# Memory key/value projection stage: interleaving the output-projection weight splits with the memory weight chunks

A Trainium2 kernel in raw Bass, reviewed for correctness before it was run.

## The reference

~~~python
import functools
import jax, jax.numpy as jnp
from jax import lax
import numpy as np
D_MODEL = 1024
BATCH = 1
SEQ = 2048
DEPTH = 2
DEC_BATCH = 8
DEC_SEQ = 1
PAST_LEN = 8192
PAGE_SIZE = 128
N_A = DEPTH // 2
N_B = DEPTH - N_A
HEAD_DIM = 128
D_CONV = D_MODEL
CONV_W = 3
DIL_CONFIGS = ((128, 1), (512, 4), (2048, 16))
N_GROUPS = len(DIL_CONFIGS)
DIL_HEADS = 4
D_DIL = DIL_HEADS * HEAD_DIM
MEM_LEN = 256
MEM_HEADS = 4
D_MEM = MEM_HEADS * HEAD_DIM
BAND_BLOCK = 128
EPS = 1e-6
NEG = -1e30
D_IN_A = 4 * D_CONV + 2 * D_MEM
D_IN_B = N_GROUPS * D_DIL + D_DIL + 2 * D_MEM
D_KV = N_GROUPS * 2 * D_DIL
kernel_name = "yoco_shortconv_dilated_swa_memxattn_step"
def rms_norm(x, g):
    xf = x.astype(jnp.float32)
    y = xf * lax.rsqrt(jnp.mean(xf * xf, axis=-1, keepdims=True) + EPS) * g.astype(jnp.float32)
    return y.astype(x.dtype)
def mem_kv_proj(mem, norm_g, w, k_norm_g):
    b, m, _ = mem.shape
    kv = (rms_norm(mem, norm_g) @ w).reshape(b, m, 2, MEM_HEADS, HEAD_DIM)
    k = rms_norm(kv[:, :, 0], k_norm_g)
    return jnp.stack([k, kv[:, :, 1]], axis=2)
def mem_attend(q, mem_kv):
    s = jnp.einsum('bthe,bmhe->bhtm', q, mem_kv[:, :, 0], preferred_element_type=jnp.float32)
    p = jax.nn.softmax(s, axis=-1)
    return jnp.einsum('bhtm,bmhe->bthe', p, mem_kv[:, :, 1].astype(jnp.float32)).astype(q.dtype)
def shared_kv(x, kv_norm_g, w_kv, k_norm_g):
    b, t, _ = x.shape
    kv = (rms_norm(x, kv_norm_g) @ w_kv).reshape(b, t, N_GROUPS, 2, DIL_HEADS, HEAD_DIM)
    k = rms_norm(kv[:, :, :, 0], k_norm_g[:, None, :])
    return k, kv[:, :, :, 1]
def band_attend(q, k, v, d, nw):
    b, s_len, h, e = q.shape
    span = d * BAND_BLOCK
    s_pad = -(-s_len // span) * span
    n = s_pad // d
    nb = n // BAND_BLOCK
    def to_res(a):
        a = jnp.pad(a, ((0, 0), (0, s_pad - s_len), (0, 0), (0, 0)))
        a = a.reshape(b, n, d, h, e).transpose(0, 2, 1, 3, 4)
        return a.reshape(b, d, nb, BAND_BLOCK, h, e)
    def with_prev(a):
        prev = jnp.pad(a, ((0, 0), (0, 0), (1, 0), (0, 0), (0, 0), (0, 0)))[:, :, :-1]
        return jnp.concatenate([prev, a], axis=3)
    qb = to_res(q)
    kk = with_prev(to_res(k))
    vv = with_prev(to_res(v))
    s = jnp.einsum('brnqhe,brnkhe->brnhqk', qb, kk, preferred_element_type=jnp.float32)
    qi = jnp.arange(BAND_BLOCK)[:, None]
    kj = jnp.arange(2 * BAND_BLOCK)[None, :]
    rel = qi + BAND_BLOCK - kj
    valid = (rel >= 0) & (rel <= nw)
    has_prev = (jnp.arange(nb)[:, None, None] > 0) | (kj >= BAND_BLOCK)[None]
    valid = valid[None] & has_prev
    s = jnp.where(valid[None, None, :, None], s, NEG)
    m = jnp.max(s, axis=-1, keepdims=True)
    p = jnp.exp(s - m)
    l = jnp.sum(p, axis=-1, keepdims=True)
    o = jnp.einsum('brnhqk,brnkhe->brnqhe', p / l, vv.astype(jnp.float32)).astype(q.dtype)
    lse = (m + jnp.log(l))[..., 0]
    o = o.reshape(b, d, n, h, e).transpose(0, 2, 1, 3, 4).reshape(b, s_pad, h, e)[:, :s_len]
    lse = lse.transpose(0, 1, 2, 4, 3).reshape(b, d, n, h).transpose(0, 2, 1, 3)
    lse = lse.reshape(b, s_pad, h)[:, :s_len]
    return o, lse
def strided_gather_attend(q, kk, vv, d, nw):
    t_len = q.shape[1]
    l_len = kk.shape[1] - t_len
    rows = l_len + jnp.arange(t_len)[:, None] - d * jnp.arange(nw + 1)[None, :]
    valid = rows >= 0
    idx = jnp.maximum(rows, 0)
    kg = kk[:, idx]
    vg = vv[:, idx]
    s = jnp.einsum('bthe,btshe->bhts', q, kg, preferred_element_type=jnp.float32)
    s = jnp.where(valid[None, None], s, NEG)
    m = jnp.max(s, axis=-1, keepdims=True)
    p = jnp.exp(s - m)
    l = jnp.sum(p, axis=-1, keepdims=True)
    o = jnp.einsum('bhts,btshe->bthe', p / l, vg.astype(jnp.float32)).astype(q.dtype)
    lse = (m + jnp.log(l))[..., 0].transpose(0, 2, 1)
    return o, lse
def combine_groups(outs, lses):
    o = jnp.stack(outs, axis=2).astype(jnp.float32)
    w = jax.nn.softmax(jnp.stack(lses, axis=2), axis=2)
    return jnp.sum(o * w[..., None], axis=2).astype(outs[0].dtype)
def dilated_prompt(q, k, v):
    outs, lses = [], []
    for g, (win, d) in enumerate(DIL_CONFIGS):
        o, lse = band_attend(q[:, :, g], k[:, :, g], v[:, :, g], d, win // d)
        outs.append(o)
        lses.append(lse)
    return combine_groups(outs, lses)
def dilated_sample(q, k_new, v_new, bufs):
    outs, lses = [], []
    for g, (win, d) in enumerate(DIL_CONFIGS):
        kk = jnp.concatenate([bufs[g][:, :, 0], k_new[:, :, g]], axis=1)
        vv = jnp.concatenate([bufs[g][:, :, 1], v_new[:, :, g]], axis=1)
        o, lse = strided_gather_attend(q[:, :, g], kk, vv, d, win // d)
        outs.append(o)
        lses.append(lse)
    return combine_groups(outs, lses)
def conv_layer(x, conv_state, mem_kv, norm_g, w_in, conv_w, mem_q_g, w_out):
    b, t, _ = x.shape
    z = rms_norm(x, norm_g) @ w_in
    hh, c, bg, g, mq, mg = jnp.split(
        z, [D_CONV, 2 * D_CONV, 3 * D_CONV, 4 * D_CONV, 4 * D_CONV + D_MEM], axis=-1)
    u = c * hh
    ext = jnp.concatenate([conv_state, u], axis=1)
    y = sum(conv_w[j] * ext[:, j:j + t] for j in range(CONV_W))
    conv_out = jax.nn.silu(g) * bg * y
    q = rms_norm(mq.reshape(b, t, MEM_HEADS, HEAD_DIM), mem_q_g) * (HEAD_DIM ** -0.5)
    mem_out = mem_attend(q, mem_kv).reshape(b, t, D_MEM) * jax.nn.silu(mg)
    out = jnp.concatenate([conv_out, mem_out], axis=-1) @ w_out
    return x + out, ext[:, -(CONV_W - 1):]
def dil_layer(x, dil_fn, mem_kv, norm_g, w_in, q_norm_g, mem_q_g, w_out):
    b, t, _ = x.shape
    z = rms_norm(x, norm_g) @ w_in
    qd, gd, mq, mg = jnp.split(
        z, [N_GROUPS * D_DIL, (N_GROUPS + 1) * D_DIL, (N_GROUPS + 1) * D_DIL + D_MEM], axis=-1)
    qd = rms_norm(qd.reshape(b, t, N_GROUPS, DIL_HEADS, HEAD_DIM), q_norm_g[:, None, :]) * (HEAD_DIM ** -0.5)
    dil_out = dil_fn(qd).reshape(b, t, D_DIL) * jax.nn.silu(gd)
    q = rms_norm(mq.reshape(b, t, MEM_HEADS, HEAD_DIM), mem_q_g) * (HEAD_DIM ** -0.5)
    mem_out = mem_attend(q, mem_kv).reshape(b, t, D_MEM) * jax.nn.silu(mg)
    out = jnp.concatenate([dil_out, mem_out], axis=-1) @ w_out
    return x + out
def setup_inputs(seed: int = 0) -> dict:
    key = jax.random.key(seed)
    ks = jax.random.split(key, 24)
    f32 = jnp.float32
    def nrm(k, shape, scale=1.0):
        return jax.random.normal(k, shape, f32) * scale
    def gain(k, shape):
        return 1.0 + 0.1 * jax.random.normal(k, shape, f32)
    win = [min(w, PAST_LEN) for w, _ in DIL_CONFIGS]
    return {
        "x_prompt": nrm(ks[0], (BATCH, SEQ, D_MODEL)),
        "x_sample": nrm(ks[1], (DEC_BATCH, DEC_SEQ, D_MODEL)),
        "cache_mem_kv": nrm(ks[2], (DEPTH, DEC_BATCH, MEM_LEN, 2, MEM_HEADS, HEAD_DIM)),
        "state_conv": nrm(ks[3], (N_A, DEC_BATCH, CONV_W - 1, D_CONV)),
        "cache_dil0_kv": nrm(ks[4], (DEC_BATCH, win[0], 2, DIL_HEADS, HEAD_DIM)),
        "cache_dil1_kv": nrm(ks[5], (DEC_BATCH, win[1], 2, DIL_HEADS, HEAD_DIM)),
        "cache_dil2_kv": nrm(ks[6], (DEC_BATCH, win[2], 2, DIL_HEADS, HEAD_DIM)),
        "mem_prompt": nrm(ks[7], (BATCH, MEM_LEN, D_MODEL)),
        "norm_a": gain(ks[8], (N_A, D_MODEL)),
        "w_in_a": nrm(ks[9], (N_A, D_MODEL, D_IN_A), D_MODEL ** -0.5),
        "conv_w_a": nrm(ks[10], (N_A, CONV_W, D_CONV), CONV_W ** -0.5),
        "w_out_a": nrm(ks[11], (N_A, D_CONV + D_MEM, D_MODEL), (D_CONV + D_MEM) ** -0.5),
        "norm_b": gain(ks[12], (N_B, D_MODEL)),
        "w_in_b": nrm(ks[13], (N_B, D_MODEL, D_IN_B), D_MODEL ** -0.5),
        "q_norm_b": gain(ks[14], (N_B, N_GROUPS, HEAD_DIM)),
        "w_out_b": nrm(ks[15], (N_B, D_DIL + D_MEM, D_MODEL), (D_DIL + D_MEM) ** -0.5),
        "kv_norm": gain(ks[16], (D_MODEL,)),
        "w_kv": nrm(ks[17], (D_MODEL, D_KV), D_MODEL ** -0.5),
        "k_norm_dil": gain(ks[18], (N_GROUPS, HEAD_DIM)),
        "mem_norm": gain(ks[19], (DEPTH, D_MODEL)),
        "w_mem_kv": nrm(ks[20], (DEPTH, D_MODEL, 2 * D_MEM), D_MODEL ** -0.5),
        "mem_k_norm": gain(ks[21], (DEPTH, HEAD_DIM)),
        "mem_q_norm": gain(ks[22], (DEPTH, HEAD_DIM)),
    }
def reference(x_prompt, x_sample, cache_mem_kv, state_conv, cache_dil0_kv, cache_dil1_kv,
              cache_dil2_kv, mem_prompt, norm_a, w_in_a, conv_w_a, w_out_a, norm_b, w_in_b,
              q_norm_b, w_out_b, kv_norm, w_kv, k_norm_dil, mem_norm, w_mem_kv, mem_k_norm,
              mem_q_norm):
    mem_kv_p = jnp.stack([mem_kv_proj(mem_prompt, mem_norm[l], w_mem_kv[l], mem_k_norm[l])
                          for l in range(DEPTH)])
    xp, xs = x_prompt, x_sample
    s_len = x_prompt.shape[1]
    conv_p, conv_s = [], []
    dil_p_state, dil_s_state = [], []
    dil_p_fn = dil_s_fn = None
    for l in range(DEPTH):
        if l < N_A:
            a = l
            zero_state = jnp.zeros((xp.shape[0], CONV_W - 1, D_CONV), xp.dtype)
            xp, cp = conv_layer(xp, zero_state, mem_kv_p[l], norm_a[a], w_in_a[a], conv_w_a[a],
                                mem_q_norm[l], w_out_a[a])
            xs, cs = conv_layer(xs, state_conv[a], cache_mem_kv[l], norm_a[a], w_in_a[a],
                                conv_w_a[a], mem_q_norm[l], w_out_a[a])
            conv_p.append(cp)
            conv_s.append(cs)
        else:
            if l == N_A:
                kp, vp = shared_kv(xp, kv_norm, w_kv, k_norm_dil)
                ks_, vs_ = shared_kv(xs, kv_norm, w_kv, k_norm_dil)
                dil_p_fn = functools.partial(dilated_prompt, k=kp, v=vp)
                dil_s_fn = functools.partial(dilated_sample, k_new=ks_, v_new=vs_,
                                             bufs=(cache_dil0_kv, cache_dil1_kv, cache_dil2_kv))
                for g, (win, _) in enumerate(DIL_CONFIGS):
                    keep = min(win, s_len)
                    dil_p_state.append(jnp.stack([kp[:, -keep:, g], vp[:, -keep:, g]], axis=2))
                    dil_s_state.append(jnp.stack([ks_[:, :, g], vs_[:, :, g]], axis=2))
            bl = l - N_A
            xp = dil_layer(xp, dil_p_fn, mem_kv_p[l], norm_b[bl], w_in_b[bl], q_norm_b[bl],
                           mem_q_norm[l], w_out_b[bl])
            xs = dil_layer(xs, dil_s_fn, cache_mem_kv[l], norm_b[bl], w_in_b[bl], q_norm_b[bl],
                           mem_q_norm[l], w_out_b[bl])
    conv_prompt = jnp.stack(conv_p)
    conv_sample = jnp.stack(conv_s)
    return (xp, xs, mem_kv_p, conv_prompt, conv_sample,
            dil_p_state[0], dil_p_state[1], dil_p_state[2],
            dil_s_state[0], dil_s_state[1], dil_s_state[2])
_drawn_inputs = setup_inputs
def setup_inputs(seed=0):
    import zlib
    import numpy as np
    out = dict(_drawn_inputs(seed))
    spreads = {}
    factors = {'cache_dil0_kv': 3.062,
     'cache_dil1_kv': 2.984,
     'cache_dil2_kv': 3.062,
     'norm_b': 7.015,
     'q_norm_b': 8.0,
     'mem_q_norm': 8.0}
    for name, (base, spread) in spreads.items():
        noise = np.random.default_rng([zlib.crc32(name.encode()), seed]).standard_normal(out[name].shape)
        drawn = base * np.exp(spread * noise) if base else spread * noise
        out[name] = __import__('jax').numpy.asarray(drawn.astype(out[name].dtype))
    for name, factor in factors.items():
        out[name] = (out[name] * factor).astype(out[name].dtype)
    return out
~~~

## The kernel before

This version passed the check below.

Parts that the change does not touch are left out, as marked.

~~~python
from contextlib import ExitStack
import concourse.bass as bass
import numpy as np
from concourse import mybir
F32 = mybir.dt.float32
F32R = mybir.dt.float32r
ACT = mybir.ActivationFunctionType
ALU = mybir.AluOpType
AX = mybir.AxisListType
P = 128
D = 1024
KD = D // P
T = 2048
NT = T // P
S = 8
TS = T + S
HD = 128
H = 4
C = H * HD
MEM = 256
MT = MEM // P
TB = 4
NW = TB * C // T * 512
EPS = 1e-6
NEG = -1e30
SCALE = HD ** -0.5
DIL = ((128, 1), (512, 4), (2048, 16))
OW = C + 2 * H
NCONV = KD
# ... lines 30 to 38 left out
class Core:
    def __init__(self, nc, ctx, io):
        self.nc, self.ctx, self.io = nc, ctx, io
        self.ps = ctx.enter_context(nc.psum_tensor("ps", [P, 8, 512], F32))
        self.ident = ctx.enter_context(nc.sbuf_tensor("ident", [P, P], F32))
    def sems(self, stack, tag, names):
        sems = [self.nc.alloc_semaphore(f"{tag}_{n}") for n in names.split()]
# ... lines 46 to 48 left out
    def sb(self, stack, name, shape, dt=F32):
        return stack.enter_context(self.nc.sbuf_tensor(name, shape, dt))
def setup_stage(core, gains):
    nc = core.nc
    with ExitStack() as st:
# ... lines 54 to 63 left out
        def _(sp):
            sp.dma_start(gains[:, :], core.io["gain_cols"]).then_inc(loaded, 16)
            sp.wait_ge(loaded, 16)
def split_weight_chunk_act(act, raw, w_hi, gain):
    return act.activation(w_hi, raw, ACT.Copy, scale=gain)
def split_weight_chunk_dve(dve, raw, w_hi, w_lo, gain):
    return dve.scalar_tensor_tensor(out=w_lo, in0=raw, scalar=gain, in1=w_hi,
                                    op0=ALU.mult, op1=ALU.subtract)
# ... lines 72 to 75 left out
def prep_stage(core, tag, x, x_s, xt_hi, xt_lo, w_src, w_hi, w_lo, gain):
    nc, ps, ident = core.nc, core.ps, core.ident
    U = 4
    with ExitStack() as st:
# ... lines 80 to 95 left out
        def _(sp):
            for k in range(4):
                sp.dma_start(raw[:, k, :], w_src[k * P:(k + 1) * P, :]).then_inc(raw_in[k], 16)
            def load(q, u, first):
                if not first:
                    sp.wait_ge(scaled, q * U + (u - U + 1))
                sp.dma_start(xb[:, u, :], x[ds(q * (U * P) + u * P, P), :]).then_inc(x_in[u], 16)
                if first:
                    sp.wait_ge(w_lo_done, u + 1)
                    sp.dma_start(raw[:, u, :], w_src[(4 + u) * P:(5 + u) * P, :]).then_inc(raw_in[u], 16)
            turns(sp, load)
            sp.wait_ge(scaled, NT - U + 1)
            sp.dma_start(xb[0:S, 0, :], x_s).then_inc(x_in[0], 16)
        @block.scalar
        def _(act):
# ... lines 111 to 125 left out
            def split(k):
                act.wait_ge(raw_in[k % 4], 16 * (k // 4 + 1))
                split_weight_chunk_act(act, raw[:, k % 4, :], w_hi[:, k, :], gain[:, k:k + 1]).then_inc(w_hi_done, 1)
            def step(q, u, first):
                square(q, u, first)
# ... lines 131 to 143 left out
        def _(dve):
            def scale(q, u, first, n=P):
                u2 = u % 2
                dve.wait_ge(rooted, q * U + (u + 1))
# ... lines 148 to 157 left out
            def split(k):
                dve.wait_ge(w_hi_done, k + 1)
                split_weight_chunk_dve(dve, raw[:, k % 4, :], w_hi[:, k, :], w_lo[:, k, :],
                                       gain[:, k:k + 1]).then_inc(w_lo_done, 1)
            def step(q, u, first):
                scale(q, u, first)
# ... lines 164 to 174 left out
            low(NT // U, 0, S)
            dve.wait_ge(w_lo_done, KD)
        @block.tensor
        def _(pe):
# ... lines 179 to 190 left out
def conv_stage(core, w_all, xt_hi, xt_lo, wh, wl, gain):
    nc, ps, io = core.nc, core.ps, core.io
    tail_s = io["tail_s"].rearrange("s (a c) -> s a c", a=2)
    OPS = 7
    BOPS = TB * OPS + 9
    BMUL = TB * 4 + 1
    W0, W1, W2, S0, S1 = range(5)
    with ExitStack() as st:
# ... lines 199 to 211 left out
        BOUT = 4 * 16
# ... lines 213 to 217 left out
        def _(sp):
            def body(q, first):
                for j in range(2):
# ... lines 221 to 223 left out
                    for k in range(KD):
                        if not (first and j == 0 and k < 2):
                            sp.wait_ge(w_lo_done, q * (2 * KD) + (j * KD + k - 1))
                        sp.dma_start(raw[:, k % 2, :],
                                     w_all[ds((q * 2 + (j + 1)) * D + k * P, P), :]).then_inc(raw_in[k % 2], 16)
# ... lines 229 to 252 left out
        def _(act):
            def split(q, j, k):
                act.wait_ge(raw_in[k % 2], q * (KD * 16) + (j * (KD // 2) + k // 2 + 1) * 16)
                split_weight_chunk_act(act, raw[:, k % 2, :], wh[1 - j][:, k, :], gain[:, k:k + 1]
                                       ).then_inc(w_hi_done, 1)
            def body(q, first):
                for j in range(2):
                    blk = q * 2 + j
                    begun = not (first and j == 0)
                    for b in range(TB):
                        slot = (j * (TB + 1) + b) % 2
                        step = blk * TB + b
                        u_new = u[:, b % 2, 2:514]
                        act.wait_ge(multiplied, blk * BMUL + b * 4 + 1)
                        if begun or b:
                            act.wait_ge(ops, blk * BOPS + b * OPS)
                        if b == 0 and begun:
                            act.wait_ge(block_out, blk * BOUT)
                        act.activation(u_new, ps[:, slot * 4, :], ACT.Copy).then_inc(c_copied, 1)
# ... lines 272 to 274 left out
                        if b == 0:
                            act.wait_ge(taps_in[j], q * 16 + 16)
                        act.activation(o[:, :], u_new, ACT.Copy, scale=taps[:, j, 2:3]).then_inc(tapped, 1)
                        act.wait_ge(multiplied, blk * BMUL + b * 4 + 3)
                        act.activation(t[:, :], ps[:, slot * 4 + 2, :], ACT.Sigmoid).then_inc(gated, 1)
                        split(q, j, 2 * b)
                        split(q, j, 2 * b + 1)
                    slot = (j * (TB + 1) + TB) % 2
                    act.wait_ge(multiplied, (blk + 1) * BMUL)
                    act.wait_ge(ops, blk * BOPS + TB * OPS)
                    act.activation(u_s, ps[0:S, slot * 4, 0:P], ACT.Copy).then_inc(c_copied, 1)
# ... lines 286 to 288 left out
        def _(dve):
            def split(q, j, k):
                dve.wait_ge(w_hi_done, q * (2 * KD) + (j * KD + k + 1))
                split_weight_chunk_dve(dve, raw[:, k % 2, :], wh[1 - j][:, k, :], wl[1 - j][:, k, :],
                                       gain[:, k:k + 1]).then_inc(w_lo_done, 1)
            def body(q, first):
                for j in range(2):
                    blk = q * 2 + j
                    for b in range(TB):
# ... lines 298 to 302 left out
                        if b == 0:
                            dve.memset(u[:, 0, 0:2], 0.0).then_inc(ops, 1)
                        else:
                            dve.tensor_copy(u[:, b % 2, 0:2], u[:, 1 - b % 2, 512:514]).then_inc(ops, 1)
                        dve.wait_ge(c_copied, blk * (TB + 1) + (b + 1))
                        dve.wait_ge(multiplied, blk * BMUL + b * 4 + 2)
                        dve.tensor_tensor(u_new, ps[:, slot * 4 + 1, :], u_new, ALU.mult).then_inc(ops, 1)
                        dve.wait_ge(tapped, blk * TB + (b + 1))
# ... lines 311 to 317 left out
                        dve.tensor_tensor(t[:, :], ps[:, slot * 4 + 2, :], t[:, :], ALU.mult).then_inc(ops, 1)
                        dve.wait_ge(multiplied, blk * BMUL + b * 4 + 4)
                        dve.wait_ge(ops, at + 5)
                        dve.tensor_tensor(t[:, :], ps[:, slot * 4 + 3, :], t[:, :], ALU.mult).then_inc(ops, 1)
# ... lines 322 to 345 left out
            loop(dve, body)
            dve.wait_ge(w_lo_done, NCONV * KD)
        @block.tensor
        def _(pe):
            def body(q, first):
                for j in range(2):
                    blk = q * 2 + j
                    begun = not (first and j == 0)
                    if begun:
                        pe.wait_ge(w_lo_done, blk * KD)
                    for b in range(TB):
                        slot = (j * (TB + 1) + b) % 2
                        if b >= 1 and (begun or b >= 2):
                            pe.wait_ge(ops, blk * BOPS + (b - 1) * OPS)
                        elif b == 0 and begun:
                            pe.wait_ge(ops, (blk - 1) * BOPS + TB * OPS)
                        for part in range(4):
                            for k in range(KD):
                                cols, toks = slice(part * P, (part + 1) * P), slice(b * 512, (b + 1) * 512)
                                m = split3(pe, ps[:, slot * 4 + part, :], wh[j][:, k, cols], wl[j][:, k, cols],
                                           xt_hi[:, k, toks], xt_lo[:, k, toks], k == 0, k == KD - 1)
                            m.then_inc(multiplied, 1)
                    slot = (j * (TB + 1) + TB) % 2
                    pe.wait_ge(ops, blk * BOPS + (TB - 1) * OPS)
                    for k in range(KD):
                        m = split3(pe, ps[0:S, slot * 4, :], xt_hi[:, k, T:TS], xt_lo[:, k, T:TS],
                                   wh[j][:, k, :], wl[j][:, k, :], k == 0, k == KD - 1)
                    m.then_inc(multiplied, 1)
            loop(pe, body)
def tokens_stage(core, tag, w_all, blocks, xt_hi, xt_lo, wh, wl):
    nc, ps, io = core.nc, core.ps, core.io
    N = NT + 1
    count = lambda b, kind: sum(blk[0] == kind for blk in blocks[:b])
    with ExitStack() as st:
        raw = core.sb(st, f"{tag}_raw", [P, 2, C])
        o = core.sb(st, f"{tag}_o", [P, 2, C])
        grow = core.sb(st, f"{tag}_grow", [P, C])
        stat = core.sb(st, f"{tag}_stat", [P, 2, 3, H])
        (raw_in0, raw_in1, grow_in, w_hi_done, w_lo_done, multiplied, squared, acted, inverted, o_done,
         o_out0, o_out1) = core.sems(
            st, tag, "raw_in0 raw_in1 grow_in w_hi_done w_lo_done multiplied squared acted inverted "
                     "o_done o_out0 o_out1")
        raw_in, o_out = (raw_in0, raw_in1), (o_out0, o_out1)
        block = st.enter_context(nc.Block())
        rows = lambda i: P if i < NT else S
        @block.sync
        def _(sp):
            for b, (kind, dst, gain, g) in enumerate(blocks):
                if kind == "norm":
                    if b:
                        sp.wait_ge(o_done, b * N)
                    sp.dma_start(grow[:, :], io["gain_rows"][g:g + 1, :].to_broadcast([P, C])).then_inc(grow_in, 16)
                if gain is not None:
                    for k in range(KD):
                        if b * KD + k >= 2:
                            sp.wait_ge(w_lo_done, b * KD + k - 1)
                        sp.dma_start(raw[:, k % 2, :], w_all[b * D + k * P:b * D + (k + 1) * P, :]
                                     ).then_inc(raw_in[k % 2], 16)
        @block.gpsimd
        def _(pool):
            for b, (kind, dst, gain, g) in enumerate(blocks):
                for i in range(N):
                    n, tile = rows(i), b * N + i
                    pool.wait_ge(o_done, tile + 1)
                    pool.dma_start(dst[i * P:i * P + n, :], o[0:n, tile % 2, :]).then_inc(o_out[tile % 2], 16)
            for slot in range(2):
                pool.wait_ge(o_out[slot], 16 * ((len(blocks) * N + 1 - slot) // 2))
        @block.scalar
        def _(act):
            for b, (kind, dst, gain, g) in enumerate(blocks):
                for i in range(N):
                    n, tile = rows(i), b * N + i
                    slot = tile % 2
                    act.wait_ge(multiplied, tile + 1)
                    if kind != "copy" and tile >= 2:
                        act.wait_ge(o_out[slot], 16 * (tile // 2))
                    if kind == "norm":
# ... lines 423 to 427 left out
                        act.wait_ge(squared, count(b, "norm") * N + i + 1)
                        act.activation(stat[0:n, slot, 1, :], stat[0:n, slot, 0, :], ACT.Sqrt, scale=1.0 / HD,
                                       bias=EPS).then_inc(acted, 1)
                    if kind == "silu":
                        act.activation(o[0:n, slot, :], ps[0:n, slot, :], ACT.Sigmoid).then_inc(acted, 1)
                    if gain is not None and i % 2 == 1:
                        k = i // 2
                        act.wait_ge(raw_in[k % 2], 16 * (b * KD // 2 + k // 2 + 1))
                        split_weight_chunk_act(act, raw[:, k % 2, :], wh[1 - b % 2][:, k, :],
                                               gain[:, k:k + 1]).then_inc(w_hi_done, 1)
        @block.vector
        def _(dve):
            for b, (kind, dst, gain, g) in enumerate(blocks):
                if kind == "norm":
                    dve.wait_ge(grow_in, 16 * (count(b, "norm") + 1))
                for i in range(N):
                    n, tile = rows(i), b * N + i
                    slot = tile % 2
                    if kind == "copy":
                        dve.wait_ge(multiplied, tile + 1)
                        if tile >= 2:
                            dve.wait_ge(o_out[slot], 16 * (tile // 2))
                        dve.tensor_copy(o[0:n, slot, :], ps[0:n, slot, :]).then_inc(o_done, 1)
                    else:
                        dve.wait_ge(acted, (b - count(b, "copy")) * N + i + 1)
                    if kind == "silu":
                        dve.tensor_tensor(o[0:n, slot, :], ps[0:n, slot, :], o[0:n, slot, :],
                                          ALU.mult).then_inc(o_done, 1)
                    if kind == "norm":
# ... lines 457 to 463 left out
                        m.then_inc(o_done, 1)
                    if gain is not None and i % 2 == 1:
                        k = i // 2
                        dve.wait_ge(w_hi_done, b * KD + k + 1)
                        split_weight_chunk_dve(dve, raw[:, k % 2, :], wh[1 - b % 2][:, k, :],
                                               wl[1 - b % 2][:, k, :], gain[:, k:k + 1]).then_inc(w_lo_done, 1)
        @block.tensor
        def _(pe):
            for b in range(len(blocks)):
                if b:
                    pe.wait_ge(w_lo_done, b * KD)
                for i in range(N):
                    n, tile = rows(i), b * N + i
                    if tile >= 2:
                        pe.wait_ge(o_done, tile - 1)
                    acc = ps[0:n, tile % 2, :]
                    for k in range(KD):
                        x_hi = xt_hi[:, k, i * P:i * P + n]
                        x_lo = xt_lo[:, k, i * P:i * P + n]
                        pe.matmul(acc, x_hi, wh[b % 2][:, k, :], start=(k == 0), stop=False)
                        pe.matmul(acc, x_hi, wl[b % 2][:, k, :], start=False, stop=False)
                        m = pe.matmul(acc, x_lo, wh[b % 2][:, k, :], start=False, stop=(k == KD - 1))
                    m.then_inc(multiplied, 1)
def memkv_stage(core, layer, w_mem, out_kv, wo_src, wo_chunks, wo_hi, wo_lo, kt_hi, kt_lo, v_hi, v_lo,
                mem_gain, norm_row):
    nc, ps, io, ident = core.nc, core.ps, core.io, core.ident
    tag = f"memkv{layer}"
    NB = 2
    with ExitStack() as st:
        mem = core.sb(st, f"{tag}_mem", [P, MT, D])
        mn = core.sb(st, f"{tag}_mn", [P, MT, D])
        mt_hi = core.sb(st, f"{tag}_mthi", [P, KD, MEM], F32R)
        mt_lo = core.sb(st, f"{tag}_mtlo", [P, KD, MEM], F32R)
        raw = core.sb(st, f"{tag}_raw", [P, 4, C])
        mw_hi = core.sb(st, f"{tag}_mwhi", [P, 4, C], F32R)
        mw_lo = core.sb(st, f"{tag}_mwlo", [P, 4, C], F32R)
        kv = core.sb(st, f"{tag}_kv", [P, NB, MT, C])
        grow = core.sb(st, f"{tag}_grow", [P, C])
        stat = core.sb(st, f"{tag}_stat", [P, MT, 3, H + 1])
        names = ("mem_in grow_in raw_in0 raw_in1 raw_in2 raw_in3 squared rooted inverted scaled turned "
                 "hi_done lo_done w_hi_done w_lo_done multiplied ksquared krooted kinverted kv_done v_hi_done "
                 "kturned khi_done klo_done v_lo_done kv_out")
        (mem_in, grow_in, raw_in0, raw_in1, raw_in2, raw_in3, squared, rooted, inverted, scaled, turned,
         hi_done, lo_done, w_hi_done, w_lo_done, multiplied, ksquared, krooted, kinverted, kv_done, v_hi_done,
         kturned, khi_done, klo_done, v_lo_done, kv_out) = core.sems(st, tag, names)
        raw_in = (raw_in0, raw_in1, raw_in2, raw_in3)
        block = st.enter_context(nc.Block())
        MEMC = KD * NB
        TOTAL = MEMC + 2 * wo_chunks
        def chunk_source(c):
            if c < MEMC:
                k, b = c // NB, c % NB
                return w_mem[k * P:(k + 1) * P, b * C:(b + 1) * C]
            k, half = (c - MEMC) // 2, (c - MEMC) % 2
            return wo_src[k * P:(k + 1) * P, half * C:(half + 1) * C]
        def chunk_split(c):
            if c < MEMC:
                return mw_hi[:, c % 4, :], mw_lo[:, c % 4, :]
            k, half = (c - MEMC) // 2, (c - MEMC) % 2
            cols = slice(half * C, (half + 1) * C)
            return wo_hi[:, k, cols], wo_lo[:, k, cols]
        @block.sync
        def _(sp):
            sp.dma_start(mem[:, :, :], io["mem_prompt"].rearrange("(m p) d -> p m d", p=P)).then_inc(mem_in, 16)
            sp.dma_start(grow[:, :], io["gain_rows"][norm_row:norm_row + 1, :].to_broadcast([P, C])
                         ).then_inc(grow_in, 16)
            for c in range(TOTAL):
                if c >= 4:
                    sp.wait_ge(w_lo_done, c - 3)
                sp.dma_start(raw[:, c % 4, :], chunk_source(c)).then_inc(raw_in[c % 4], 16)
        @block.gpsimd
        def _(pool):
            for b in range(NB):
                for m in range(MT):
                    pool.wait_ge(kv_done, b * MT + m + 1)
                    pool.dma_start(out_kv[m * P:(m + 1) * P, b * C:(b + 1) * C], kv[:, b, m, :]
                                   ).then_inc(kv_out, 16)
            pool.wait_ge(kv_out, 16 * NB * MT)
        @block.scalar
        def _(act):
            act.wait_ge(mem_in, 16)
            for m in range(MT):
                act.activation(mn[:, m, :], mem[:, m, :], ACT.Square,
                               accum_out=stat[:, m, 0, H:H + 1]).then_inc(squared, 1)
            for m in range(MT):
                act.wait_ge(squared, m + 1)
                act.activation(stat[:, m, 1, H:H + 1], stat[:, m, 0, H:H + 1], ACT.Sqrt, scale=1.0 / D,
                               bias=EPS).then_inc(rooted, 1)
            for m in range(MT):
                act.wait_ge(turned, m + 1)
                act.activation(mt_hi[:, :, m * P:(m + 1) * P],
                               ps[:, 2 * m:2 * m + 2, :].rearrange("p a (b t) -> p (a b) t", t=P),
                               ACT.Copy).then_inc(hi_done, 1)
            def split(c):
                act.wait_ge(raw_in[c % 4], 16 * (c // 4 + 1))
                if 4 <= c < MEMC:
                    act.wait_ge(multiplied, c - 3)
                scale = mem_gain[:, c // NB:c // NB + 1] if c < MEMC else 1.0
                split_weight_chunk_act(act, raw[:, c % 4, :], chunk_split(c)[0], scale).then_inc(w_hi_done, 1)
            for c in range(MEMC):
                split(c)
            act.wait_ge(multiplied, MEMC)
            for m in range(MT):
                for h in range(H):
                    sq = act.activation(kv[:, 0, m, h * HD:(h + 1) * HD], ps[:, 4 + m, h * HD:(h + 1) * HD],
                                        ACT.Square, accum_out=stat[:, m, 0, h:h + 1])
                sq.then_inc(ksquared, 1)
            for m in range(MT):
                act.wait_ge(ksquared, m + 1)
                act.activation(stat[:, m, 1, 0:H], stat[:, m, 0, 0:H], ACT.Sqrt, scale=1.0 / HD,
                               bias=EPS).then_inc(krooted, 1)
            for m in range(MT):
                act.activation(v_hi[:, m, :], ps[:, 6 + m, :], ACT.Copy).then_inc(v_hi_done, 1)
            act.wait_ge(kturned, 1)
            act.activation(kt_hi[:, :, :].rearrange("p h m -> p (h m)"),
                           ps[:, 0:2, :].rearrange("p a b -> p (a b)"), ACT.Copy).then_inc(khi_done, 1)
            for c in range(MEMC, TOTAL):
                split(c)
        @block.vector
        def _(dve):
            for m in range(MT):
                dve.wait_ge(rooted, m + 1)
                dve.reciprocal(stat[:, m, 2, H:H + 1], stat[:, m, 1, H:H + 1]).then_inc(inverted, 1)
                dve.wait_ge(inverted, m + 1)
                dve.tensor_scalar(mn[:, m, :], mem[:, m, :], stat[:, m, 2, H:H + 1], None, ALU.mult
                                  ).then_inc(scaled, 1)
            for m in range(MT):
                dve.wait_ge(hi_done, m + 1)
                dve.tensor_tensor(mt_lo[:, :, m * P:(m + 1) * P],
                                  ps[:, 2 * m:2 * m + 2, :].rearrange("p a (b t) -> p (a b) t", t=P),
                                  mt_hi[:, :, m * P:(m + 1) * P], ALU.subtract).then_inc(lo_done, 1)
            def split(c):
                dve.wait_ge(w_hi_done, c + 1)
                scale = mem_gain[:, c // NB:c // NB + 1] if c < MEMC else 1.0
                split_weight_chunk_dve(dve, raw[:, c % 4, :], *chunk_split(c), scale).then_inc(w_lo_done, 1)
            for c in range(MEMC):
                split(c)
            dve.wait_ge(grow_in, 16)
            for m in range(MT):
                dve.wait_ge(krooted, m + 1)
                dve.reciprocal(stat[:, m, 2, 0:H], stat[:, m, 1, 0:H]).then_inc(kinverted, 1)
                dve.wait_ge(kinverted, m + 1)
                for h in range(H):
                    cols = slice(h * HD, (h + 1) * HD)
                    k = dve.scalar_tensor_tensor(out=kv[:, 0, m, cols], in0=ps[:, 4 + m, cols],
                                                 scalar=stat[:, m, 2, h:h + 1], in1=grow[:, cols],
                                                 op0=ALU.mult, op1=ALU.mult)
                k.then_inc(kv_done, 1)
            for m in range(MT):
                dve.wait_ge(v_hi_done, m + 1)
                dve.tensor_copy(kv[:, 1, m, :], ps[:, 6 + m, :]).then_inc(kv_done, 1)
                dve.tensor_tensor(v_lo[:, m, :], ps[:, 6 + m, :], v_hi[:, m, :], ALU.subtract).then_inc(v_lo_done, 1)
            dve.wait_ge(khi_done, 1)
            dve.tensor_tensor(kt_lo[:, :, :].rearrange("p h m -> p (h m)"),
                              ps[:, 0:2, :].rearrange("p a b -> p (a b)"),
                              kt_hi[:, :, :].rearrange("p h m -> p (h m)"), ALU.subtract).then_inc(klo_done, 1)
            for c in range(MEMC, TOTAL):
                split(c)
            dve.wait_ge(w_lo_done, TOTAL)
        @block.tensor
        def _(pe):
            for m in range(MT):
                pe.wait_ge(scaled, m + 1)
                for k in range(KD):
                    at = (k % 4) * P
                    t = pe.transpose(ps[:, 2 * m + k // 4, at:at + P], mn[:, m, k * P:(k + 1) * P], ident[:, :])
                t.then_inc(turned, 1)
            pe.wait_ge(lo_done, MT)
            for c in range(MEMC):
                k, b = c // NB, c % NB
                pe.wait_ge(w_lo_done, c + 1)
                for m in range(MT):
                    acc = ps[:, 4 + 2 * b + m, :]
                    x_hi, x_lo = mt_hi[:, k, m * P:(m + 1) * P], mt_lo[:, k, m * P:(m + 1) * P]
                    pe.matmul(acc, x_hi, mw_hi[:, c % 4, :], start=(k == 0), stop=False)
                    pe.matmul(acc, x_hi, mw_lo[:, c % 4, :], start=False, stop=False)
                    mm = pe.matmul(acc, x_lo, mw_hi[:, c % 4, :], start=False, stop=(k == KD - 1))
                mm.then_inc(multiplied, 1)
            pe.wait_ge(kv_done, MT)
            for h in range(H):
                for m in range(MT):
                    at = (h % 2) * MEM + m * P
                    t = pe.transpose(ps[:, h // 2, at:at + P], kv[:, 0, m, h * HD:(h + 1) * HD], ident[:, :])
            t.then_inc(kturned, 1)
def out_stage(core, layer, src, x, y, wo_hi, wo_lo, kt_hi, kt_lo, v_hi, v_lo):
    nc, ps, ident = core.nc, core.ps, core.ident
    tag = f"out{layer}"
    conv = layer == 0
    MIX = KD if conv else H
    KO = MIX + H
    with ExitStack() as st:
        q_b = core.sb(st, f"{tag}_q", [P, 2, C])
        g_b = core.sb(st, f"{tag}_g", [P, 2, C])
        x_b = core.sb(st, f"{tag}_x", [P, 2, D])
        qt_hi = core.sb(st, f"{tag}_qthi", [P, C], F32R)
        qt_lo = core.sb(st, f"{tag}_qtlo", [P, C], F32R)
        prob = core.sb(st, f"{tag}_prob", [P, H, MEM])
        pt_hi = core.sb(st, f"{tag}_pthi", [P, H * MT, P], F32R)
        pt_lo = core.sb(st, f"{tag}_ptlo", [P, H * MT, P], F32R)
        og = core.sb(st, f"{tag}_og", [P, C])
        cat_hi = core.sb(st, f"{tag}_cathi", [P, 2, KO, P], F32R)
        cat_lo = core.sb(st, f"{tag}_catlo", [P, 2, KO, P], F32R)
        y_b = core.sb(st, f"{tag}_y", [P, 2, D])
        stat = core.sb(st, f"{tag}_stat", [P, 4, H])
        if conv:
            c_b = core.sb(st, f"{tag}_c", [P, 2, KD, P])
        else:
            grp = core.sb(st, f"{tag}_grp", [P, 2, 3, OW])
            gd_b = core.sb(st, f"{tag}_gd", [P, 2, C])
            od = core.sb(st, f"{tag}_od", [P, C])
            cstat = core.sb(st, f"{tag}_cstat", [P, 6, 3 * H])
        names = ("q_in0 q_in1 g_in0 g_in1 x_in0 x_in1 m_in0 m_in1 y_out0 y_out1 qturned qhi_done qlo_done "
                 "scored maxed biased exped inverted pturned phi_done plo_done summed og_done oturned ohi_done "
                 "olo_done mhi_done mlo_done left_done right_done left_added right_added mturned ops cexp")
        (q_in0, q_in1, g_in0, g_in1, x_in0, x_in1, m_in0, m_in1, y_out0, y_out1, qturned, qhi_done, qlo_done,
         scored, maxed, biased, exped, inverted, pturned, phi_done, plo_done, summed, og_done, oturned, ohi_done,
# ... lines 680 to 682 left out
        MLOADS = 1 if conv else 4
        COPS = 10
        block = st.enter_context(nc.Block())
        LAST = (NT // 2 - 1, 1)
        def before(q, u):
            return (q, 0) if u else (q - 1, 1)
        def count(q, u, extra=1):
            return q * 2 + (u + extra)
        @block.sync
        def _(sp):
            def load(q, u, first, second=False):
                n = q * (2 * P) + u * P
                if second and u == 0:
                    sp.wait_ge(og_done, 1)
                elif not first:
                    sp.wait_ge(right_added, count(q, u, -2))
                sp.dma_start(q_b[:, u, :], src["q"][ds(n, P), :]).then_inc(q_in[u], 16)
                if conv:
                    sp.dma_start(c_b[:, u, :, :], src["conv_t"].rearrange("(k p) t -> p k t", p=P)[:, :, ds(n, P)]
                                 ).then_inc(m_in[u], 16)
                else:
                    sp.dma_start(gd_b[:, u, :], src["gd"][ds(n, P), :]).then_inc(m_in[u], 16)
                    for g in range(3):
                        sp.dma_start(grp[:, u, g, :], src["grp"][ds(n + g * T, P), :]).then_inc(m_in[u], 16)
                sp.dma_start(g_b[:, u, :], src["mg"][ds(n, P), :]).then_inc(g_in[u], 16)
                if not (first and u == 0):
                    sp.dma_start(x_b[:, 1 - u, :], x[ds(q * (2 * P) + (u - 1) * P, P), :]).then_inc(x_in[1 - u], 16)
            for u in range(2):
                load(0, u, True)
            for u in range(2):
                load(1, u, False, second=True)
            with sp.Fori(2, NT // 2) as q:
                for u in range(2):
# ... lines 716 to 728 left out
        def _(act):
# ... lines 730 to 733 left out
            def step(q, u, first):
                if not conv:
                    act.wait_ge(ops, q * (2 * COPS) + (u * COPS + 2))
                    act.activation(cstat[:, 2, :], cstat[:, 1, :], ACT.Exp, scale=SCALE).then_inc(cexp, 1)
                act.wait_ge(qturned, count(q, u))
                act.activation(qt_hi[:, :], ps[:, 0, :], ACT.Copy).then_inc(qhi_done, 1)
                if not (first and u == 0):
                    high_o(*before(q, u))
                if conv:
# ... lines 743 to 745 left out
                for h in range(H):
                    e = act.activation(prob[:, h, :], ps[:, 1 + h // 2, (h % 2) * MEM:(h % 2 + 1) * MEM], ACT.Exp,
                                       scale=SCALE, bias=stat[:, 1, h:h + 1], accum_out=stat[:, 2, h:h + 1])
                e.then_inc(exped, 1)
                act.wait_ge(pturned, count(q, u))
# ... lines 751 to 759 left out
        def _(dve):
# ... lines 761 to 767 left out
            def combine(q, u):
# ... lines 769 to 784 left out
                for g in range(3):
                    for h in range(H):
                        cols = slice(h * HD, (h + 1) * HD)
                        w = cstat[:, 5, g * H + h:g * H + h + 1]
                        if g == 0:
                            m = dve.tensor_scalar(od[:, cols], grp[:, u, g, cols], w, None, ALU.mult)
                        else:
                            m = dve.scalar_tensor_tensor(out=od[:, cols], in0=grp[:, u, g, cols], scalar=w,
                                                         in1=od[:, cols], op0=ALU.mult, op1=ALU.add)
# ... lines 794 to 819 left out
            def step(q, u, first, second=False):
                if not conv:
                    joint_max(q, u)
                if not (first and u == 0):
                    gate(*before(q, u))
                dve.wait_ge(qhi_done, count(q, u))
                dve.tensor_tensor(qt_lo[:, :], ps[:, 0, :], qt_hi[:, :], ALU.subtract).then_inc(qlo_done, 1)
                if not (first and u == 0):
                    low_o(*before(q, u))
                if not first:
# ... lines 830 to 835 left out
                if conv:
                    dve.wait_ge(mhi_done, count(q, u))
                    dve.tensor_tensor(cat_lo[:, u, 0:KD, :], c_b[:, u, :, :], cat_hi[:, u, 0:KD, :], ALU.subtract
                                      ).then_inc(mlo_done, 1)
                else:
                    combine(q, u)
                dve.wait_ge(exped, count(q, u))
                dve.reciprocal(stat[:, 3, :], stat[:, 2, :]).then_inc(inverted, 1)
                if not (first and u == 0):
                    add_left(*before(q, u), first or (second and u == 0))
                dve.wait_ge(phi_done, count(q, u))
                dve.tensor_tensor(pt_lo[:, :, :].rearrange("p a b -> p (a b)"),
# ... lines 848 to 854 left out
            for u in range(2):
                step(0, u, True)
            for u in range(2):
                step(1, u, False, second=True)
            with dve.Fori(2, NT // 2) as q:
                for u in range(2):
# ... lines 861 to 867 left out
        def _(pe):
# ... lines 869 to 904 left out
            def step(q, u, first):
# ... lines 906 to 910 left out
                if started:
                    pe.wait_ge(qlo_done if conv else mlo_done, count(q, u, 0))
                turn(0, q_b[:, u, :]).then_inc(qturned, 1)
                if not first:
# ... lines 915 to 944 left out
def dil_stage(core, g, q_src, kv_src, dst, masks_r, ident_r, zeros):
# ... lines 946 to 948 left out
    U = 4
    TURNS = NT // U
# ... lines 951 to 1205 left out
def dec_stage(core, layer, src, x_s, y_s, wo_hi, wo_lo):
# ... lines 1207 to 1209 left out
    MIX = KD if conv else H
    KO = MIX + H
    HS = H * S
    NG = len(DIL)
    GW = P + S
    NZ = 3 if conv else 2 + NG
    NP = 4
    SP = S // NP
    WIN = HS + S
    with ExitStack() as st:
# ... lines 1220 to 1260 left out
        LOADS = 2 if conv else 3
        TURNED, MSC, DSC, MPT, DPT, SUMS = 0, 1, 2, 3, 4, 5
# ... lines 1263 to 1428 left out
        def _(dve):
# ... lines 1430 to 1439 left out
            if conv:
# ... lines 1441 to 1443 left out
                dve.tensor_tensor(cat_lo[:, 0:KD, :].rearrange("p k s -> p (k s)"), turned,
                                  cat_hi[:, 0:KD, :].rearrange("p k s -> p (k s)"), ALU.subtract).then_inc(clo, 1)
            dve.wait_ge(zeroed, 2 if conv else 4)
            if not conv:
                for g in range(NG):
# ... lines 1449 to 1505 left out
def build(nc, io):
    with ExitStack() as ctx:
# ... lines 1508 to 1511 left out
        def wide(stack, name):
            return [core.sb(stack, f"{name}_{n}", shape, F32R)
                    for n, shape in (("xthi", [P, KD, TS]), ("xtlo", [P, KD, TS]),
                                     ("wh0", [P, KD, C]), ("wl0", [P, KD, C]))]
        def output_side(layer, w_mem, w_out, chunks, mem_norm, src, x, x_s, y, y_s):
            with ExitStack() as st:
                wo_hi = core.sb(st, f"wohi{layer}", [P, chunks, D], F32R)
# ... lines 1519 to 1566 left out
def kernel(**inputs):
# ... lines 1568 to 1585 left out
    arrays = {
# ... lines 1587 to 1595 left out
        "gain_rows": np.tile(rows, (1, H)),
# ... lines 1597 to 1608 left out
    for name, v in arrays.items():
        io[name] = nc.dram_tensor(f"{name}_dram", v.shape, F32, kind="ExternalInput").ap()
    for name, shape in outs.items():
        io[name] = nc.dram_tensor(f"{name}_dram", shape, F32, kind="ExternalOutput").ap()
    for name, shape in scratch.items():
        io[name] = nc.dram_tensor(f"{name}_dram", shape, F32, kind="Internal").ap()
# ... lines 1615 to 1630 left out
~~~

## The change

The stage streams 128×512 weight chunks through four raw buffers and splits each into high and low float32r halves on ScalarE and VectorE. Before the change, all 16 memory-projection chunks went first and all output-projection chunks followed. The new version builds one `order` list that places output chunks after each memory chunk from the fifth on, so the loading and splitting engines have work while they would otherwise wait for TensorE to free an `mw` slot. Chunks that do not divide evenly keep their old place after the key and value work.

~~~diff
--- before.py
+++ after.py
@@ -508,21 +508,35 @@
          kturned, khi_done, klo_done, v_lo_done, kv_out) = core.sems(st, tag, names)
         raw_in = (raw_in0, raw_in1, raw_in2, raw_in3)
         block = st.enter_context(nc.Block())
         MEMC = KD * NB
-        TOTAL = MEMC + 2 * wo_chunks
-        def chunk_source(c):
-            if c < MEMC:
-                k, b = c // NB, c % NB
-                return w_mem[k * P:(k + 1) * P, b * C:(b + 1) * C]
-            k, half = (c - MEMC) // 2, (c - MEMC) % 2
-            return wo_src[k * P:(k + 1) * P, half * C:(half + 1) * C]
-        def chunk_split(c):
-            if c < MEMC:
-                return mw_hi[:, c % 4, :], mw_lo[:, c % 4, :]
-            k, half = (c - MEMC) // 2, (c - MEMC) % 2
+        SLOTS = 4
+        OUTC = 2 * wo_chunks
+        each = OUTC // (MEMC - SLOTS)
+        order, w = [], 0
+        for c in range(MEMC):
+            order.append((True, c))
+            if c >= SLOTS:
+                order += [(False, w + n) for n in range(each)]
+                w += each
+        order += [(False, c) for c in range(w, OUTC)]
+        TOTAL = len(order)
+        place = {chunk: n for n, chunk in enumerate(order)}
+        LEFT = OUTC - w
+        def chunk_source(n):
+            mem_chunk, c = order[n]
+            k, b = c // 2, c % 2
+            return (w_mem if mem_chunk else wo_src)[k * P:(k + 1) * P, b * C:(b + 1) * C]
+        def chunk_split(n):
+            mem_chunk, c = order[n]
+            if mem_chunk:
+                return mw_hi[:, c % SLOTS, :], mw_lo[:, c % SLOTS, :]
+            k, half = c // 2, c % 2
             cols = slice(half * C, (half + 1) * C)
             return wo_hi[:, k, cols], wo_lo[:, k, cols]
+        def chunk_gain(n):
+            mem_chunk, c = order[n]
+            return mem_gain[:, c // NB:c // NB + 1] if mem_chunk else 1.0
         @block.sync
         def _(sp):
             sp.dma_start(mem[:, :, :], io["mem_prompt"].rearrange("(m p) d -> p m d", p=P)).then_inc(mem_in, 16)
             sp.dma_start(grow[:, :], io["gain_rows"][norm_row:norm_row + 1, :].to_broadcast([P, C])
@@ -555,13 +569,13 @@
                                ps[:, 2 * m:2 * m + 2, :].rearrange("p a (b t) -> p (a b) t", t=P),
                                ACT.Copy).then_inc(hi_done, 1)
             def split(c):
                 act.wait_ge(raw_in[c % 4], 16 * (c // 4 + 1))
-                if 4 <= c < MEMC:
-                    act.wait_ge(multiplied, c - 3)
-                scale = mem_gain[:, c // NB:c // NB + 1] if c < MEMC else 1.0
-                split_weight_chunk_act(act, raw[:, c % 4, :], chunk_split(c)[0], scale).then_inc(w_hi_done, 1)
-            for c in range(MEMC):
+                mem_chunk, m = order[c]
+                if mem_chunk and m >= SLOTS:
+                    act.wait_ge(multiplied, m - SLOTS + 1)
+                split_weight_chunk_act(act, raw[:, c % 4, :], chunk_split(c)[0], chunk_gain(c)).then_inc(w_hi_done, 1)
+            for c in range(TOTAL - LEFT):
                 split(c)
             act.wait_ge(multiplied, MEMC)
             for m in range(MT):
                 for h in range(H):
@@ -576,9 +590,9 @@
                 act.activation(v_hi[:, m, :], ps[:, 6 + m, :], ACT.Copy).then_inc(v_hi_done, 1)
             act.wait_ge(kturned, 1)
             act.activation(kt_hi[:, :, :].rearrange("p h m -> p (h m)"),
                            ps[:, 0:2, :].rearrange("p a b -> p (a b)"), ACT.Copy).then_inc(khi_done, 1)
-            for c in range(MEMC, TOTAL):
+            for c in range(TOTAL - LEFT, TOTAL):
                 split(c)
         @block.vector
         def _(dve):
             for m in range(MT):
@@ -593,11 +607,10 @@
                                   ps[:, 2 * m:2 * m + 2, :].rearrange("p a (b t) -> p (a b) t", t=P),
                                   mt_hi[:, :, m * P:(m + 1) * P], ALU.subtract).then_inc(lo_done, 1)
             def split(c):
                 dve.wait_ge(w_hi_done, c + 1)
-                scale = mem_gain[:, c // NB:c // NB + 1] if c < MEMC else 1.0
-                split_weight_chunk_dve(dve, raw[:, c % 4, :], *chunk_split(c), scale).then_inc(w_lo_done, 1)
-            for c in range(MEMC):
+                split_weight_chunk_dve(dve, raw[:, c % 4, :], *chunk_split(c), chunk_gain(c)).then_inc(w_lo_done, 1)
+            for c in range(TOTAL - LEFT):
                 split(c)
             dve.wait_ge(grow_in, 16)
             for m in range(MT):
                 dve.wait_ge(krooted, m + 1)
@@ -616,9 +629,9 @@
             dve.wait_ge(khi_done, 1)
             dve.tensor_tensor(kt_lo[:, :, :].rearrange("p h m -> p (h m)"),
                               ps[:, 0:2, :].rearrange("p a b -> p (a b)"),
                               kt_hi[:, :, :].rearrange("p h m -> p (h m)"), ALU.subtract).then_inc(klo_done, 1)
-            for c in range(MEMC, TOTAL):
+            for c in range(TOTAL - LEFT, TOTAL):
                 split(c)
             dve.wait_ge(w_lo_done, TOTAL)
         @block.tensor
         def _(pe):
@@ -630,9 +643,9 @@
                 t.then_inc(turned, 1)
             pe.wait_ge(lo_done, MT)
             for c in range(MEMC):
                 k, b = c // NB, c % NB
-                pe.wait_ge(w_lo_done, c + 1)
+                pe.wait_ge(w_lo_done, place[True, c] + 1)
                 for m in range(MT):
                     acc = ps[:, 4 + 2 * b + m, :]
                     x_hi, x_lo = mt_hi[:, k, m * P:(m + 1) * P], mt_lo[:, k, m * P:(m + 1) * P]
                     pe.matmul(acc, x_hi, mw_hi[:, c % 4, :], start=(k == 0), stop=False)
~~~

## The check

The check is the build for the chip, then a run in the instruction-level simulator with its race detector on. The run must end, and the outputs must be finite and agree with the reference within bounds. The ways it can end:

A. it passes
B. a data race: two accesses to the same memory (SBUF, PSUM or DRAM) that nothing orders, a PSUM bank conflict among them
C. a semaphore race: a wait that different increments can meet, or an increment or clear that is not ordered with a wait and can change what the wait sees
D. deadlock or hang: instructions wait on each other for ever, whether the build finds the cycle, the simulator stops, or the run times out
E. NaN or inf turns up in an output or on the way
F. wrong values: finite, but they differ from the reference by more than the check allows
G. a read of memory that was never written or still holds another tile's data, or an access out of bounds
H. the build refuses the kernel: no space, an operand or instruction that the hardware rules do not allow, or a check of the builder such as low-precision accumulation
I. the chip stops the program with an error

## The review, before the run

**Order list.** `MEMC` is 16 and `SLOTS` is 4. From `KO = MIX + H`, `wo_chunks` should be 12 for layer 0 and 8 for layer 1, so `OUTC` is 24 or 16 and `each` is 2 or 1.
- Layer 0: four memory chunks, then twelve groups of one memory and two output chunks. `w` = 24, `LEFT` = 0, `TOTAL` = 40.
- Layer 1: twelve groups of two. `w` = 12, `LEFT` = 4, `TOTAL` = 32.
- The trailing append does not change `w`, so `LEFT` is right. Every chunk appears exactly once. The keys `(True, c)` and `(False, c)` are distinct in `place`.

**`raw` slots.** These go by position `n % 4`. SP waits `w_lo_done >= c - 3` before reloading, which means the DVE split of position c-4 is done. That split followed the ACT split through `w_hi_done`. `raw_in[c % 4]` has one DMA in flight at a time, and `16 * (c // 4 + 1)` still counts positions. Safe.

**`mw_hi`/`mw_lo` slots.** These go by memory index on all sides: `chunk_split` uses `c % SLOTS` after unpacking, and PE reads `mw_hi[:, c % 4, :]` with its own memory index. ACT waits `multiplied >= m - SLOTS + 1`, so the matmuls of chunk m-4 are done. DVE's write of `mw_lo` follows through `w_hi_done`. Safe.

**PE reads.** `pe.wait_ge(w_lo_done, place[True, c] + 1)` uses the position. For layer 0, chunk 4 is at position 4 and chunk 5 at 7, so the waits are 5 and 8. DVE is the only incrementer and goes in order. A wait left at `c + 1` would have been early, but it was converted.

**Deadlock.** In layer 0, ACT at position 37 (memory chunk 15) waits `multiplied >= 12`. PE reaches that after chunk 11 at position 25, needing `w_lo_done >= 26`. Every dependency points to an earlier position. ACT and DVE both run `TOTAL - LEFT` splits before the key work, so neither needs the other's later half. In layer 1 the four tail splits come after `khi_done`, as before.

**Destinations, sources and gains.** `wo_hi`/`wo_lo` are written once per chunk, are separate from the stage's local tensors, and are not read by PE in this block. `w_mem` and `w_out` both have 1024 columns, so `c // 2, c % 2` indexes both correctly. `mem_gain` uses the original memory index through `c // NB`, 0 to 7. Output chunks keep 1.0. The arithmetic and K order are unchanged.

**PSUM.** The moved splits touch only SBUF. Banks 4 to 7 are still read after `multiplied >= MEMC`, and the evacuation and transposes keep their waits.

**Least trusted: the end of the DVE stream in layer 0.** `klo_done` and `v_lo_done` have no explicit waiter. Formerly the final splits came after the `kt_lo` write, so `dve.wait_ge(w_lo_done, TOTAL)` also covered it. With `LEFT` = 0, `w_lo_done` is already 40 before the key work starts. That wait no longer covers the `v_lo` or `kt_lo` writes, which PE reads in a later stage.

The end of `nc.Block()` may then give the ordering. If it is a barrier with a drain, the writes have landed, since the Trainium skill's PSUM page says a drain waits for the engine to go fully idle.

The old code appears to depend on this already. In `prep_stage`, `low(NT // U, 0, S)` is the last DVE write, and the `w_lo_done` wait after it appears to count splits from the first turn only. The elided lines prevent full proof. The other engines' last work is covered: `kturned` is waited on by ACT, `khi_done` by DVE, and `kv_out` by Pool.

**Capacity.** There are no new tensors or semaphores. Only the order of existing instructions changes.

Chances: A 84%, B 7%, C 3%, D 2%, E 0.5%, F 1.5%, G 1%, H 0.5%, I 0.5%.

Forecast: A

## The result

The version passed the check.

## Which parts matter

Each of these was run through the same check:

- the change without its part at lines 559 to 563 (from `if 4 <= c < MEMC:`) of the kernel before: deadlocked ("DeadlockException: Deadlock detected! / simulate(): machine quiescent with 53 timeline(s) still parked — deadlock: /   core 0 I-5019: parked on SemWait { wait: SyncWait { sync_type: semaphore, id: 114, ant_name: Some("memkv0_w_lo_done"), wait_mode: sem_ge_imm, wait_value: Some(11), wait_reg: None }, receive_overhead_ns: 0 }")
- the change without its part at lines 597 to 599 (from `scale = mem_gain[:, c // NB:c // NB + 1] if c < MEMC else 1.0`) of the kernel before: deadlocked ("DeadlockException: Deadlock detected! / simulate(): machine quiescent with 54 timeline(s) still parked — deadlock: /   core 0 I-5031: parked on SemWait { wait: SyncWait { sync_type: semaphore, id: 114, ant_name: Some("memkv0_w_lo_done"), wait_mode: sem_ge_imm, wait_value: Some(17), wait_reg: None }, receive_overhead_ns: 0 }")
- the change without its part at lines 634 to 634 (from `pe.wait_ge(w_lo_done, c + 1)`) of the kernel before: failed with a data race ("RaceCondition: Single-core race (core 0) / READ(memkv0_mwhi) without proper synchronization with prior op WRITE(memkv0_mwhi) which is Activation instruction #359, but this READ is only synchronized with Activation instructions through #357. / Prior Instruction I-5111 : ACT Activation wait:S[memkv0_multiplied]>=2 out=[dt.float32r@memkv0_mwhi_set+512:[[2048, 128], [1, 512]]] in=[dt.float32@memkv0_raw_set+1536:[[2048, 128], [1, 512]], 0, dt.float32@gains_set+26:[[40, 128], [1, 1]], 0] func=ActivationFunctionType.Copy  update:S[memkv0_w_hi_done]++1")

## Why

The change leaves the work the same and alters only its order. Two kinds of number now exist: a chunk's position in `order`, and a memory chunk's own index. The version holds because each wait uses the right one.

**Which number each place uses.** `raw` slots, `raw_in`, `w_hi_done` and `w_lo_done` go by position. `mw_hi`, `mw_lo`, `multiplied` and the gain column go by memory index. The race report above fits the layout worked out for layer 0: memory chunk 5 sits at position 7, with two output chunks between it and memory chunk 4.

**PE reading `mw_hi`.** `pe.wait_ge(w_lo_done, place[True, c] + 1)` waits for the split at the chunk's position. The run without this part raced. The racing write waits for `multiplied` >= 2, so m - 4 + 1 = 2 and m = 5. It writes at `memkv0_mwhi_set+512`, which is slot 1 = 5 % 4. It reads at `memkv0_raw_set+1536`, which is slot 3 = 7 % 4.

The old wait for chunk 5 asked for 6, which position 5 meets, while the data arrives at position 7. The report's gap, Activation #359 against #357, is those two positions. Chunk 4 sits at position 4, so both forms agree there and chunk 5 is the first to differ.

**ACT reusing `mw` slots.** `act.wait_ge(multiplied, m - SLOTS + 1)` waits for the matmuls of memory chunk m - 4. Without this part, ACT at position 10 waits first for `multiplied` >= 7 and only then splits. Seven needs PE to finish memory chunk 6. PE's wait for `w_lo_done` >= 11 stands before those matmuls, and 11 needs the split at position 10. ACT and PE hold each other, and the reported value is 11. SP's load of position 14 also waits for 11, so the message does not say which engine the printed line belongs to.

**DVE's loop length.** `for c in range(TOTAL - LEFT):` has the same length as ACT's. Without this part, DVE stops after positions 0 to 15 and goes on to `krooted`.
- ACT raises `krooted` only after all 40 splits and `multiplied` >= 16, and it stops at position 20 for a raw chunk.
- SP has not loaded position 20, because that load first waits for `w_lo_done` >= 17.
- PE waits for 17 too, for memory chunk 8 at position 16.
- DVE has no split left ahead of `krooted`, so 17 never comes. The run reported 17.

**`raw` reuse and progress.** SP's unchanged `sp.wait_ge(w_lo_done, c - 3)` counts positions, as the splits do. In the full version, SP's wait for a free `raw` buffer and ACT's wait for a free `mw` slot point to earlier positions. ACT at position 37, for memory chunk 15, needs memory chunk 11 from position 25.

**End of the stage.** In layer 0 `LEFT` is 0, so `dve.wait_ge(w_lo_done, TOTAL)` no longer follows a split that comes after `kt_lo`. In the passing run the race detector reported no later access unordered with those writes. The printed lines do not show by what; the end of the `nc.Block()` is the likely place.

**Not settled.** No run isolates the two tail ranges, ACT's loop length, the source and slot helpers, or the gains. The first part left out also held ACT's loop length, but that run hangs at position 10, before the old loop's end. Two of the parts left out also held the change of gain, but both runs deadlocked, so neither shows the effect of a wrong gain. No timing is shown, so whether the interleaving saves time is open.

## On a chip

A simulator pass leaves open whether the last `v_lo` and `kt_lo` writes of layer 0 have landed on a chip before a later stage reads them, since no wait inside the block covers them any more. The Trainium skill's PSUM page says that a drain waits for the engine to go idle while a trailing nop's increment is not a completion signal; how the block end is built is not shown, so beyond that this rests on nothing shown.

## The review in hindsight

The review was right. The step that decided it was separating position from memory index at each use: `raw` "by position `n % 4`", `mw` "by memory index on all sides", and the PE wait by `place`. Its worked case, "chunk 4 is at position 4 and chunk 5 at 7", is the pair on which the run without the PE part raced, and it said that "A wait left at `c + 1` would have been early".

Its deadlock step, that every dependency points to an earlier position and that both engines run `TOTAL - LEFT` splits before the key work, names the two conditions whose loss hung the other runs.

It also noticed that the final `w_lo_done` wait stops covering `kt_lo` in layer 0, and left that to the block end. The pass agrees with this, though it does not prove the mechanism. No real flaw stands out.

## What to carry to other kernels

When a change interleaves two streams that were consecutive, give every semaphore and slot one index, stream position or per-stream number, and check each wait against it from the first item where the two differ onward. Here the unconverted PE wait raced at chunk 5, the first memory chunk to differ, while the unconverted ACT wait was still met there and hung only at position 10. Check also where each engine leaves the shared loop, since DVE with the old length deadlocked the kernel. Finally, look at any closing wait on a count: if its last increment has moved earlier, it may no longer cover the writes that come after it.
